# A change to a kernel

A Trainium2 kernel in Tile. Each change is traced through the code before it is run; then its result is given, and at the end why.

## The inputs

From the reference program:

~~~python
D_MODEL = 1024
BATCH = 1
SEQ = 512
DEPTH = 1
HEAD_DIM = 64
RWKV_HEADS = 8
RWKV_WIDTH = RWKV_HEADS * HEAD_DIM
ATT_Q_HEADS = 8
ATT_KV_HEADS = 2
ATT_GROUP = ATT_Q_HEADS // ATT_KV_HEADS
ATT_WIDTH = ATT_Q_HEADS * HEAD_DIM
KV_WIDTH = ATT_KV_HEADS * HEAD_DIM
WINDOW = 128
BLOCK = 128
DECAY_LORA = 32
ICLR_LORA = 32
GATE_LORA = 96
D_FF = 2816
N_BRANCH = 2
RMS_EPS = 1e-6
GN_EPS = 64e-5
RWKV_COLS = 3 * RWKV_WIDTH + DECAY_LORA + ICLR_LORA + GATE_LORA
ATT_COLS = ATT_WIDTH + 2 * KV_WIDTH
GATE_COLS = N_BRANCH * D_MODEL
IN_COLS = RWKV_COLS + ATT_COLS + GATE_COLS
kernel_name = "rwkv7_swa_sink_macaron_hybrid"
_first_inputs = setup_inputs
_narrow_inputs = setup_inputs
~~~

The reference program's inputs, by name, type and shape:

~~~text
x: float32 [1, 512, 1024]
ffn1_norm: float32 [1, 1024]
ffn1_w_gate: float32 [1, 1024, 2816]
ffn1_w_up: float32 [1, 1024, 2816]
ffn1_w_down: float32 [1, 2816, 1024]
mix_norm: float32 [1, 1024]
w_in: float32 [1, 1024, 4512]
rwkv_mu: float32 [1, 1696]
rwkv_w0: float32 [1, 512]
rwkv_w_lora_up: float32 [1, 32, 512]
rwkv_a0: float32 [1, 512]
rwkv_a_lora_up: float32 [1, 32, 512]
rwkv_g_lora_up: float32 [1, 96, 512]
rwkv_k_k: float32 [1, 512]
rwkv_k_a: float32 [1, 512]
rwkv_r_k: float32 [1, 8, 64]
rwkv_ln_w: float32 [1, 512]
rwkv_ln_b: float32 [1, 512]
attn_q_norm: float32 [1, 64]
attn_k_norm: float32 [1, 64]
attn_sinks: float32 [1, 8]
w_branch_rwkv: float32 [1, 512, 1024]
w_branch_attn: float32 [1, 512, 1024]
w_out: float32 [1, 1024, 1024]
ffn2_norm: float32 [1, 1024]
ffn2_w_gate: float32 [1, 1024, 2816]
ffn2_w_up: float32 [1, 1024, 2816]
ffn2_w_down: float32 [1, 2816, 1024]
final_norm: float32 [1, 1024]
~~~

## The kernel

This version passes the check below.

~~~python
from contextlib import ExitStack, contextmanager
import concourse.bass as bass
import concourse.tile as tile
from concourse import mybir
from concourse._compat import with_exitstack
from concourse.masks import make_identity
F32 = mybir.dt.float32
F32R = mybir.dt.float32r
U8 = mybir.dt.uint8
AF = mybir.ActivationFunctionType
ALU = mybir.AluOpType
AX = mybir.AxisListType
P = 128
T = 512
RW = 512
D = 1024
KT = D // P
DFF = 2816
FT = DFF // P
HALVES = ((0, 12), (12, 10))
HD = 64
C = 64
NCH = T // C
NB = T // P
DECAY = 0.6065306597126334
RMS_EPS = 1e-6
GN_EPS = 64e-5
NEG = -1.0e30
TINY = 1.0e-24
COL_R, COL_K, COL_V, COL_L = 0, 512, 1024, 1536
COL_Q, COL_AK, COL_AV, COL_GR, COL_GA = 1696, 2208, 2336, 2464, 3488
WU = 512
WB = {"a": (4, 4, 4), "b": (3, 3, 3)}
JOBS = ("k0 r0 v0 K V q0 k1 r1 v1 q1 g0 k2 r2 v2 g1 q2 g2 k3 r3 v3 g3 q3 "
        + " ".join([f"g{c}" for c in range(4, 16)] + [f"b{c}" for c in range(8)])).split()
STEPS = "p0 c p1 w0 a1 p2 w1 a2 p3 a3 w2 w3".split()
RATIO = 1.5
class InOrder:
    def __init__(self, tc, engine):
        self.tc, self.engine = tc, engine
    def __getattr__(self, name):
        f = getattr(self.engine, name)
        return lambda *a, **k: self.tc.keep_in_program_order(f(*a, **k))
class Interleaved:
    def __init__(self, pe, ahead):
        self.pe, self.ahead, self.credit = pe, ahead, 0.0
    def spend(self, ns):
        self.credit += RATIO * ns
        while self.credit > 0:
            self.credit -= next(self.ahead, 1e9)
    def matmul(self, out, lhsT, rhs, **k):
        self.pe.matmul(out, lhsT=lhsT, rhs=rhs, **k)
        self.spend(4 * max(_free(lhsT), _free(rhs)) / 2.4)
    def transpose(self, out, in_, ident):
        self.pe.transpose(out, in_, ident)
        self.spend(_free(in_) / 2.4)
def _free(a):
    n = 1
    for d in a.shape[1:]:
        n *= d
    return n
@with_exitstack
def hybrid_layer_kernel(
    ctx: ExitStack,
    tc: tile.TileContext,
    x, ffn1_norm, ffn1_w_gate, ffn1_w_up, ffn1_w_down, mix_norm, w_in,
    rwkv_mu, rwkv_w0, rwkv_w_lora_up, rwkv_a0, rwkv_a_lora_up, rwkv_g_lora_up,
    rwkv_k_k, rwkv_k_a, rwkv_r_k, rwkv_ln_w, rwkv_ln_b,
    attn_q_norm, attn_k_norm, attn_sinks,
    w_branch_rwkv, w_branch_attn, w_out,
    ffn2_norm, ffn2_w_gate, ffn2_w_up, ffn2_w_down, final_norm,
    out,
    dbg=None,
):
    nc = tc.nc
    v, s, g, pe, dma = nc.vector, nc.scalar, nc.gpsimd, nc.tensor, nc.sync
    ALLP = slice(0, P)
    const = ctx.enter_context(tc.tile_pool(name="const", bufs=1))
    big = ctx.enter_context(tc.tile_pool(name="big", bufs=1))
    wpool = ctx.enter_context(tc.tile_pool(name="wpool", bufs=4))
    gp = ctx.enter_context(tc.tile_pool(name="gp", bufs=1))
    dram = ctx.enter_context(tc.tile_pool(name="dram", bufs=1, space=bass.MemoryType.DRAM))
    cur = {}
    ps = ctx.enter_context(tc.tile_pool(name="ps", bufs=4, space=bass.MemoryType.PSUM))
    def debug(name, ap):
        if dbg is not None and name in dbg:
            dma.dma_start(out=dbg[name], in_=ap)
    BUFS = {"g": 10, "w": 10, "t": 4, "hl": 4, "sm": 2, "fs": 2, "pt": 2, "AR": 2, "UV": 2, "GT": 2, "X": 2, "Zq": 2, "GI": 2,
            "bv": 2, "qn": 2, "S": 3, "tb": 2, "gt": 1, "xt": 4, "P1": 1, "rq": 2, "rd": 2, "Z": 2, "YT": 2, "h": 24, "mg": 16, "o": 1}
    def slot(tag="g", shape=(P, T), dtype=F32, name=None):
        pool = gp if tag in ("g", "t", "hl", "sm", "fs", "gt") else cur["p"]
        return pool.tile(list(shape), dtype, tag=tag, name=name or tag, bufs=BUFS.get(tag, 1))
    @contextmanager
    def phase(name):
        with tc.tile_pool(name=name, bufs=1) as p_:
            cur["p"] = p_
            yield
    def psmm(st="a"):
        return ps.tile([P, T], F32, tag="mm" + st, name="mm", bufs=1)
    def pssm(st="a"):
        return ps.tile([P, T], F32, tag="sm" + st, name="sm", bufs=3)
    def load_raw(src, nk, nc_, st):
        raw = wpool.tile([P, WU], F32, tag="wr" + st, name="wr", bufs=WB[st][0])
        dma.dma_start(out=raw[:, :nk * nc_].rearrange("p (k c) -> p k c", c=nc_), in_=src)
        return raw
    def split_w(raw, nk, nc_, st):
        n = nk * nc_
        nb = WB[st]
        hi = wpool.tile([P, WU], F32R, tag="wh" + st, name="wh", bufs=nb[1])
        lo = wpool.tile([P, WU], F32R, tag="wl" + st, name="wl", bufs=nb[2])
        s.copy(out=hi[:, :n], in_=raw[:, :n])
        v.tensor_tensor(out=lo[:, :n], in0=raw[:, :n], in1=hi[:, :n].bitcast(F32), op=ALU.subtract)
        return (hi[:, :n].rearrange("p (k c) -> p k c", c=nc_),
                lo[:, :n].rearrange("p (k c) -> p k c", c=nc_))
    def load_cols(w, c0, ncols, k0=0, k1=KT, st="a", raws=None):
        r = []
        view = None if raws else w.rearrange("(k p) c -> p k c", p=P)
        step = WU // ncols
        for k in range(k0, k1, step):
            n = min(step, k1 - k)
            raw = raws.pop(0) if raws else load_raw(view[:, k:k + n, c0:c0 + ncols], n, ncols, st)
            hi, lo = split_w(raw, n, ncols, st)
            r += [(hi[:, i, :], lo[:, i, :]) for i in range(n)]
        return r
    def mm3(acc, lhs, rhs, first=True, last=True):
        n = len(lhs)
        for k in range(n):
            (ah, al), (bh, bl) = lhs[k], rhs[k]
            pe.matmul(acc, lhsT=ah, rhs=bh, start=(first and k == 0), stop=False)
            pe.matmul(acc, lhsT=ah, rhs=bl, start=False, stop=False)
            pe.matmul(acc, lhsT=al, rhs=bh, start=False, stop=(last and k == n - 1))
    def split(src, hi, lo):
        s.copy(out=hi, in_=src)
        v.tensor_tensor(out=lo, in0=src, in1=hi.bitcast(F32), op=ALU.subtract)
    ident = const.tile([P, P], F32, name="ident")
    make_identity(nc, ident)
    ones = const.tile([P, P], F32, name="ones")
    g.memset(ones, 1.0)
    bones = const.tile([P, P], F32, name="bones")
    g.memset(bones, 0.0)
    g.memset(bones[0:HD, 0:HD], 1.0)
    g.memset(bones[HD:P, HD:P], 1.0)
    eps_rms = const.tile([P, 1], F32, name="eps_rms")
    g.memset(eps_rms, RMS_EPS)
    ffn1 = phase("ffn1")
    ffn1.__enter__()
    xv = x[0].rearrange("(b p) d -> p b d", p=P)
    fn1 = slot("fn1", (P, P))
    dma.dma_start(out=fn1[0:KT, :], in_=ffn1_norm[0].rearrange("(n p) -> n p", p=P))
    xtok = []
    first = {}
    def load_x(j):
        t_ = slot("xt", (P, NB, 2 * P))
        dma.dma_start(out=t_, in_=xv[:, :, j * 2 * P:(j + 1) * 2 * P])
        xtok.append(t_)
    def load_first(which, w, u, st):
        view = w.rearrange("(k p) c -> p k c", p=P)
        first.setdefault(which, []).append(load_raw(view[:, 4 * u:4 * u + 4, 0:P], 4, P, st))
    load_x(0)
    load_first("g", ffn1_w_gate[0], 0, "a")
    load_x(1)
    load_first("u", ffn1_w_up[0], 0, "b")
    load_x(2)
    load_x(3)
    load_first("g", ffn1_w_gate[0], 1, "a")
    load_first("u", ffn1_w_up[0], 1, "b")
    vps = pssm()
    pe.transpose(vps[:, 0:KT], fn1[0:KT, :], ident[0:KT, 0:KT])
    fn1c = const.tile([P, KT], F32, name="fn1c")
    v.tensor_copy(out=fn1c, in_=vps[:, 0:KT])
    xT = [slot("g", name="xT") for k in range(KT)]
    x1d = dram.tile([D, T], F32, name="x1d")
    xh = [big.tile([P, T], F32R, name=f"xh{k}") for k in range(KT)]
    xl = [big.tile([P, T], F32R, name=f"xl{k}") for k in range(KT)]
    xhl = list(zip(xh, xl))
    rs = big.tile([P, T], F32, name="rs")
    def gain_split(k, src, gcol):
        a = s.activation(xh[k], src, AF.Copy, scale=gcol)
        return a, v.scalar_tensor_tensor(out=xl[k], in0=src, scalar=gcol, in1=xh[k].bitcast(F32),
                                         op0=ALU.mult, op1=ALU.subtract)
    ssq_acc = {}
    def ssq_add(k, src, e=None):
        sq = slot("t")
        s.activation(sq, src, AF.Square)
        if k == 0:
            ssq_acc["t"] = sq
        else:
            o = slot("t")
            e = e or (v if k in (1, 3, 5, 7) else g)
            e.tensor_tensor(out=o, in0=ssq_acc["t"], in1=sq, op=ALU.add)
            ssq_acc["t"] = o
    def newton(var, y0, o, tag="t", add=None):
        t_ = slot(tag)
        s.activation(t_, y0, AF.Square)
        if add is None:
            v.tensor_tensor(out=t_, in0=var, in1=t_, op=ALU.mult)
        else:
            v.scalar_tensor_tensor(out=t_, in0=var, scalar=add, in1=t_, op0=ALU.add, op1=ALU.mult)
        v.scalar_tensor_tensor(out=o, in0=t_, scalar=-3.0, in1=y0, op0=ALU.add, op1=ALU.mult)
    def rs_finish():
        p_ = pssm()
        pe.matmul(p_, lhsT=ones, rhs=ssq_acc["t"], start=True, stop=True)
        var = slot("t")
        s.activation(var, p_, AF.Identity, scale=1.0 / D, bias=eps_rms)
        y0 = slot("t")
        s.activation(y0, var, AF.Abs_reciprocal_sqrt)
        m_ = slot("t")
        newton(var, y0, m_)
        v.tensor_scalar(out=rs, in0=m_, scalar1=-0.5, scalar2=None, op0=ALU.mult)
    pe, v, s = (InOrder(tc, e) for e in (nc.tensor, nc.vector, nc.scalar))
    pgu = [pssm("a"), pssm("b")]
    wgu = [[], []]
    def first_split(j):
        wgu[j] += load_cols(None, 0, P, 0, 4, st="ab"[j], raws=first["gu"[j]])
    def first_mm(k):
        for j in (0, 1):
            mm3(pgu[j], wgu[j][k:k + 1], xhl[k:k + 1], first=(k == 0), last=(k + 1 == KT))
    for k in range(KT):
        p_ = psmm("ab"[k % 2])
        for b in range(NB):
            pe.transpose(p_[:, b * P:(b + 1) * P], xtok[k // 2][:, b, (k % 2) * P:(k % 2 + 1) * P], ident)
        if k % 2:
            s.copy(out=xT[k], in_=p_)
        else:
            v.tensor_copy(out=xT[k], in_=p_)
        started = gain_split(k, xT[k], fn1c[:, k:k + 1])
        if k in (0, 1, 3, 4):
            first_split(1 - k % 2 if k > 2 else k)
        if k > 1:
            first_mm(k - 2)
        if k == KT - 1:
            nextw = [load_cols(ffn1_w_gate[0], P, P), load_cols(ffn1_w_up[0], P, P, st="b")]
    for k in (KT - 2, KT - 1):
        first_mm(k)
    pe, v, s = nc.tensor, nc.vector, nc.scalar
    later = ExitStack()
    for i_ in started:
        later.enter_context(tc.issue_after(i_.ins))
    for k in range(KT):
        ssq_add(k, xT[k], v)
    rs_finish()
    cen = const.tile([P, HD], F32, name="cen")
    for h in (0, 1):
        v.tensor_scalar(out=cen[h * HD:(h + 1) * HD, :], in0=ident[h * HD:(h + 1) * HD, h * HD:(h + 1) * HD],
                        scalar1=-1.0 / HD, scalar2=None, op0=ALU.add)
    gmask = const.tile([P, 3, C], F32, name="gmask")
    g.memset(gmask, 1.0)
    for h in (0, 1):
        sl = gmask[h * HD:(h + 1) * HD]
        for a_, op_ in ((0, ALU.is_gt), (1, ALU.is_ge)):
            g.affine_select(out=sl[:, a_, :], in_=sl[:, a_, :], compare_op=op_, fill=0.0,
                            base=0, channel_multiplier=-1, pattern=[[1, C]])
    mcur = const.tile([P, P], F32, name="mcur")
    g.memset(mcur, 1.0)
    g.affine_select(out=mcur, in_=mcur, compare_op=ALU.is_ge, fill=0.0, base=0, channel_multiplier=-1,
                    pattern=[[1, P]])
    pprev = const.tile([P, P], U8, name="pprev")
    pf = slot("t")[:, 0:P]
    g.memset(pf, 1.0)
    g.affine_select(out=pf, in_=pf, compare_op=ALU.is_gt, fill=0.0, base=0, channel_multiplier=-1,
                    pattern=[[1, P]])
    v.tensor_copy(out=pprev, in_=pf)
    negs = const.tile([P, 1], F32, name="negs")
    g.memset(negs, NEG)
    smask = const.tile([P, NCH, C], F32, name="smask")
    g.memset(smask, 1.0)
    g.memset(smask[:, :, 0:1], 0.0)
    ctiny = const.tile([P, 1], F32, name="ctiny")
    g.memset(ctiny, -TINY)
    ctiny2 = const.tile([P, 1], F32, name="ctiny2")
    g.memset(ctiny2, TINY)
    eps_gn = const.tile([P, 1], F32, name="eps_gn")
    g.memset(eps_gn, GN_EPS)
    rows = {}
    vin = slot("vin", (P, P))
    g.memset(vin, 0.0)
    pos = 0
    def add_rows(name, ap, n):
        nonlocal pos
        g.dma_start(out=vin[pos:pos + n, 0:ap.shape[-1]], in_=ap)
        rows[name] = pos
        pos += n
    add_rows("mix_norm", mix_norm[0].rearrange("(n p) -> n p", p=P), 8)
    add_rows("ffn2_norm", ffn2_norm[0].rearrange("(n p) -> n p", p=P), 8)
    add_rows("mu", rwkv_mu[0, 0:1664].rearrange("(n p) -> n p", p=P), 13)
    add_rows("mug", rwkv_mu[:, 1600:1696], 1)
    for nm, ap in (("w0", rwkv_w0), ("a0", rwkv_a0), ("k_k", rwkv_k_k), ("k_a", rwkv_k_a),
                   ("ln_w", rwkv_ln_w), ("ln_b", rwkv_ln_b)):
        add_rows(nm, ap[0].rearrange("(n p) -> n p", p=P), 4)
    add_rows("r_k", rwkv_r_k[0].rearrange("(n h) d -> n (h d)", h=2), 4)
    for nm, ap in (("qn", attn_q_norm), ("kn", attn_k_norm)):
        g.dma_start(out=vin[pos:pos + 1, 0:HD], in_=ap)
        g.dma_start(out=vin[pos:pos + 1, HD:P], in_=ap)
        rows[nm] = pos
        pos += 1
    NV = pos
    def ffn_h(wg, wu, f0, nf, ahead=None):
        hh = []
        for f in range(f0, f0 + nf):
            pw = ahead.pop(0) if ahead else None
            if not pw:
                pw = [load_cols(wg, f * P, P), load_cols(wu, f * P, P, st="b")]
            if isinstance(pw[0], list):
                w, pw = pw, [pssm(), pssm("b")]
                for j in (0, 1):
                    mm3(pw[j], w[j], xhl)
            pg, pu = pw
            sg = slot("t")
            v.tensor_tensor(out=sg, in0=pg, in1=rs, op=ALU.mult)
            s.activation(sg, sg, AF.Silu)
            v.tensor_tensor(out=sg, in0=sg, in1=pu, op=ALU.mult)
            h_ = slot("h", dtype=F32R)
            l_ = slot("h", dtype=F32R)
            split(sg, h_, l_)
            hh.append((h_, l_))
        return hh
    rsh = slot("rsh")
    v.tensor_scalar(out=rsh, in0=rs, scalar1=0.5, scalar2=None, op0=ALU.mult)
    for hi_, (f0, nf) in enumerate(HALVES):
        hh = ffn_h(ffn1_w_gate[0], ffn1_w_up[0], f0, nf, [pgu, nextw] if hi_ == 0 else None)
        if hi_ == 0:
            later.close()
            vps = pssm()
            pe.transpose(vps[:, 0:P], vin, ident)
            vec = const.tile([P, NV], F32, name="vec")
            v.tensor_copy(out=vec, in_=vps[:, 0:NV])
            def col(name, i=0):
                return vec[:, rows[name] + i:rows[name] + i + 1]
            mu0 = rows["mu"]
            omu = const.tile([P, 14], F32, name="omu")
            v.tensor_scalar(out=omu, in0=vec[:, mu0:mu0 + 14], scalar1=-1.0, scalar2=1.0, op0=ALU.mult, op1=ALU.add)
            hkk = const.tile([P, 4], F32, name="hkk")
            v.tensor_scalar(out=hkk, in0=vec[:, rows["k_k"]:rows["k_k"] + 4], scalar1=0.5, scalar2=None, op0=ALU.mult)
            omka = const.tile([P, 4], F32, name="omka")
            v.tensor_scalar(out=omka, in0=vec[:, rows["k_a"]:rows["k_a"] + 4], scalar1=-1.0, scalar2=1.0,
                            op0=ALU.mult, op1=ALU.add)
            hlnw = const.tile([P, 4], F32, name="hlnw")
            v.tensor_scalar(out=hlnw, in0=vec[:, rows["ln_w"]:rows["ln_w"] + 4], scalar1=-0.5, scalar2=None, op0=ALU.mult)
            qkg = const.tile([P, 2], F32, name="qkg")
            v.tensor_tensor(out=qkg[:, 0:1], in0=col("qn"), in1=col("kn"), op=ALU.mult)
            v.tensor_scalar(out=qkg[:, 1:2], in0=qkg[:, 0:1], scalar1=-0.5 * HD ** -0.5, scalar2=None, op0=ALU.mult)
            sink = const.tile([P, 8], F32, name="sink")
            g.dma_start(out=sink, in_=attn_sinks.partition_broadcast(P) if len(attn_sinks.shape) == 1
                        else attn_sinks[0].partition_broadcast(P))
        for k in range(KT):
            pd = psmm("ab"[k % 2])
            mm3(pd, load_cols(ffn1_w_down[0], k * P, P, f0, f0 + nf, st="ab"[k % 2]), hh)
            t_ = slot("t")
            v.tensor_tensor(out=t_, in0=pd, in1=rsh, op=ALU.mult)
            v.tensor_tensor(out=xT[k], in0=xT[k], in1=t_, op=ALU.add)
            if hi_ == 1:
                gain_split(k, xT[k], col("mix_norm", k))
                ssq_add(k, xT[k])
                dma.dma_start(out=x1d[k * P:(k + 1) * P, :], in_=xT[k])
                debug(f"x1_{k}", xT[k])
    ffn1.__exit__(None, None, None)
    rs_finish()
    win = w_in[0]
    def evac_shift(p_, mi, o, n=P):
        pt = slot("pt", (P, T + 4))
        g.memset(pt[:, 0:1], 0.0)
        v.tensor_tensor(out=pt[:n, 1:T + 1], in0=p_[:n], in1=rs[:n], op=ALU.mult)
        s.activation(o[:n], pt[:n, 1:T + 1], AF.Copy, scale=omu[:n, mi:mi + 1])
        v.scalar_tensor_tensor(out=o[:n], in0=pt[:n, 0:T], scalar=vec[:n, mu0 + mi:mu0 + mi + 1],
                               in1=o[:n], op0=ALU.mult, op1=ALU.add)
        return o
    mix1 = phase("mix1")
    mix1.__enter__()
    rsc = slot("rsc", (P, 2, NB))
    prs = pssm("b")
    for b in range(NB):
        pe.transpose(prs[:, b * P:(b + 1) * P], rs[:, b * P:(b + 1) * P], ident)
    prv = prs.rearrange("p (b c) -> p b c", c=P)[:, :, 0]
    v.tensor_copy(out=rsc[:, 0, :], in_=prv)
    s.activation(rsc[:, 1, :], prv, AF.Square, scale=HD ** -0.5)
    lor = slot("GT", (P, 4, T), name="lor")
    wlo, glo, l0, l1 = (lor[:, a, :] for a in range(4))
    s.dma_start(out=wlo[0:32, :], in_=rwkv_w_lora_up[0])
    s.dma_start(out=wlo[32:64, :], in_=rwkv_a_lora_up[0])
    s.dma_start(out=glo[0:96, :], in_=rwkv_g_lora_up[0])
    lod = dram.tile([3, RW, T], F32, name="lod")
    lw = load_cols(win, COL_L, 192)
    p0 = pssm()
    mm3(p0, [(a[:, 0:P], b[:, 0:P]) for a, b in lw], xhl)
    evac_shift(p0, 12, l0, HD)
    p1 = pssm("b")
    mm3(p1, [(a[:, HD:HD + P], b[:, HD:HD + P]) for a, b in lw], xhl)
    evac_shift(p1, 13, l1, 96)
    s.activation(l0[0:32], l0[0:32], AF.Tanh)
    s.activation(l1[0:96], l1[0:96], AF.Sigmoid)
    gd = dram.tile([2 * D, T], F32, name="gd")
    COLS = {"k": COL_K, "r": COL_R, "v": COL_V, "q": COL_Q, "K": COL_AK, "V": COL_AV, "g": COL_GR, "b": 0}
    SHIFT = {"k": 4, "r": 0, "v": 8}
    done = {}
    def finish(what, p_):
        c, i = what[0], int(what[1:] or 0)
        if c == "b":
            t_ = slot("g")
            dma.dma_start(out=t_, in_=gd[(KT + i) * P:(KT + i + 1) * P, :])
            s.activation(t_, t_, AF.Sigmoid)
            v.tensor_tensor(out=t_, in0=t_, in1=p_, op=ALU.mult)
            m2s.append(t_)
            return
        if c in SHIFT:
            o = evac_shift(p_, SHIFT[c] + i, slot("g"))
        elif c == "q":
            o = slot("w", name="qn")
            s.copy(out=o, in_=p_)
        else:
            o = slot("gt" if c == "g" else "w")
            v.tensor_tensor(out=o, in0=p_, in1=rs, op=ALU.mult)
            if c == "g":
                dma.dma_start(out=gd[i * P:(i + 1) * P, :], in_=o)
        done[what] = o
    yas = []
    m2s = []
    def dense_stream():
        units = [(j, u) for j in range(len(JOBS)) for u in ((0,) if JOBS[j][0] == "b" else (0, 1))]
        ws = []
        for n, (j, u) in enumerate(units):
            while len(ws) <= min(n + 2, len(units) - 1):
                j2, u2 = units[len(ws)]
                c, i = JOBS[j2][0], int(JOBS[j2][1:] or 0)
                ws.append(load_cols(w_branch_attn[0] if c == "b" else win, COLS[c] + i * P, P, 4 * u2, 4 * u2 + 4,
                                    st="ab"[j2 % 2]))
            c = JOBS[j][0]
            if u == 0:
                p_ = psmm("ab"[j % 2])
            if c == "b" and not yas:
                load_yas()
            last = u == (0 if c == "b" else 1)
            for k in range(4):
                mm3(p_, ws[n][k:k + 1], (yas if c == "b" else xhl)[4 * u + k:4 * u + k + 1], first=(u + k == 0),
                    last=(last and k == 3))
                yield 640.0
            if last:
                finish(JOBS[j], p_)
                yield 0.0
    def load_yas():
        for i in range(4):
            o = slot("t")
            dma.dma_start(out=o, in_=yd_[(4 + i) * P:(5 + i) * P, :])
            h_, l_ = (slot("w", dtype=F32R, name="yas") for _ in (0, 1))
            split(o, h_, l_)
            yas.append((h_, l_))
    dense = dense_stream()
    sp = Interleaved(pe, dense)
    def need(what):
        while what not in done:
            next(dense)
        return done.pop(what)
    st = [None] * 4
    for i in range(4):
        cs = slice(i * P, (i + 1) * P)
        for kind, (w_, l_, k0, k1) in enumerate(((wlo, l0, 0, 32), (wlo, l0, 32, 64), (glo, l1, 0, 96))):
            pz = pssm()
            sp.matmul(pz, lhsT=w_[k0:k1, cs], rhs=l_[k0:k1], start=True, stop=True)
            o = slot("g")
            if kind == 2:
                s.copy(out=o, in_=pz)
            else:
                s.activation(o, pz, AF.Sigmoid, bias=col(("w0", "a0")[kind], i))
            dma.dma_start(out=lod[kind, cs, :], in_=o)
    P1s = [slot("P1", (P, NCH, C))]
    for a_ in P1s:
        g.memset(a_, 0.0)
    def lod_load(kind, i):
        o = slot("g")
        dma.dma_start(out=o, in_=lod[kind, i * P:(i + 1) * P, :])
        return o
    yd_ = dram.tile([D, T], F32, name="yd_")
    def prep(i, km, rm, vm):
        sg = lod_load(0, i)
        av = lod_load(1, i)
        AR = slot("AR", (P, NCH, 2, C))
        c3 = lambda ap: ap.rearrange("p (n c) -> p n c", c=C)
        sc = slot("g")
        v.tensor_tensor_scan(out=sc, data0=smask.rearrange("p n c -> p (n c)"), data1=sg, initial=0.0,
                             op0=ALU.mult, op1=ALU.add)
        eM = slot("hl", (P, NCH))
        s.activation(eM, c3(sc)[:, :, 31], AF.Exp, scale=-DECAY)
        dc = slot("g")
        v.tensor_tensor(out=c3(dc), in0=c3(sc), in1=c3(sc)[:, :, 31:32].broadcast_to([P, NCH, C]),
                        op=ALU.subtract)
        v.tensor_tensor(out=sg, in0=dc, in1=sg, op=ALU.subtract)
        E1, E2, E3 = sg, sc, dc
        s.activation(E1, sg, AF.Exp, scale=-DECAY)
        s.activation(E2, dc, AF.Exp, scale=-DECAY)
        s.activation(E3, dc, AF.Exp, scale=DECAY)
        q = slot("hl", (P, NCH), name="qn")
        v.tensor_tensor(out=q[:, 0:NCH - 1], in0=eM[:, 1:NCH], in1=c3(E2)[:, 0:NCH - 1, C - 1], op=ALU.mult)
        sq = slot("t")
        s.activation(sq, km, AF.Square, scale=col("k_k", i))
        pss = pssm()
        sp.matmul(pss, lhsT=bones, rhs=sq, start=True, stop=True)
        var = slot("t")
        s.activation(var, pss, AF.Relu, bias=ctiny)
        y0 = slot("t")
        s.activation(y0, var, AF.Abs_reciprocal_sqrt, bias=ctiny2)
        m_ = slot("t")
        newton(var, y0, m_, add=TINY)
        nkk = slot("t")
        v.scalar_tensor_tensor(out=nkk, in0=km, scalar=hkk[:, i:i + 1], in1=m_, op0=ALU.mult, op1=ALU.mult)
        v.tensor_tensor(out=AR[:, :, 0, :], in0=c3(nkk), in1=c3(E1), op=ALU.mult)
        BK = slot("BK", (P, NCH, 3, C))
        v.scalar_tensor_tensor(out=nkk, in0=nkk, scalar=-1.0, in1=av, op0=ALU.mult, op1=ALU.mult)
        v.tensor_tensor(out=BK[:, :, 1, :], in0=c3(nkk), in1=c3(E3), op=ALU.mult)
        s.activation(av, av, AF.Identity, scale=col("k_a", i), bias=omka[:, i:i + 1])
        v.tensor_tensor(out=km, in0=km, in1=av, op=ALU.mult)
        v.tensor_tensor(out=BK[:, :, 0, :], in0=c3(km), in1=c3(E3), op=ALU.mult)
        s.copy(out=BK[:, :, 2, :], in_=BK[:, :, 0, :])
        v.tensor_tensor(out=AR[:, :, 1, :], in0=c3(rm), in1=c3(E2), op=ALU.mult)
        v.scalar_tensor_tensor(out=rm, in0=rm, scalar=col("r_k", i), in1=km, op0=ALU.mult, op1=ALU.mult)
        pb = pssm()
        sp.matmul(pb, lhsT=bones, rhs=rm, start=True, stop=True)
        bv = slot("bv")
        v.tensor_tensor(out=bv, in0=pb, in1=vm, op=ALU.mult)
        GT = slot("GT", (P, NCH, 2, 192))
        gm = gmask.rearrange("p a c -> p (a c)").unsqueeze(1).broadcast_to([P, 2, 192])
        for n in range(0, NCH, 2):
            for h, lo_ in ((0, 1), (1, 0)):
                hs = slice(h * HD, (h + 1) * HD)
                pg = pssm()[:, 0:384].rearrange("p (m c) -> p m c", m=2)
                for m in (0, 1):
                    bk = BK[hs, n + m, lo_:lo_ + 2, :]
                    sp.matmul(pg[:, m, 0:2 * C], lhsT=bk, rhs=AR[hs, n + m, :, :], start=True, stop=True)
                    sp.transpose(pg[:, m, 2 * C:3 * C], bk.rearrange("p a c -> p (a c)"), ident[hs, hs])
                v.tensor_tensor(out=GT[:, n:n + 2, h, :], in0=pg, in1=gm, op=ALU.mult)
        pvv = pssm()
        for n in range(NCH):
            ns = slice(n * C, (n + 1) * C)
            sp.matmul(pvv[HD:P, ns], lhsT=vm[0:HD, ns], rhs=cen[0:HD, :], start=True, stop=True)
            sp.matmul(pvv[0:HD, ns], lhsT=vm[HD:P, ns], rhs=cen[HD:P, :], start=True, stop=True)
        UV = slot("UV", (P, NCH, 2, C))
        s.copy(out=UV[HD:P, :, 0, :], in_=c3(pvv)[HD:P])
        v.tensor_copy(out=UV[0:HD, :, 1, :], in_=c3(pvv)[0:HD])
        return dict(AR=AR, GT=GT, UV=UV, q=q, bv=bv)
    def blocks(t, b, i, j):
        base = t[:, i * b:(i + 1) * b, j * b:(j + 1) * b]
        ap = [list(q_) for q_ in base.ap]
        return bass.AP(tensor=base.tensor, offset=base.offset, ap=[ap[0], [2 * b * 17, 8 // b], ap[1], ap[2]])
    def bmm(o, a_, b_, pr, n, b):
        pv_ = pr[:, 0:n * b ** 3].rearrange("p (m s c u) -> p m s c u", m=n, s=b, c=b)
        sh = [HD, b, b, b]
        for m in range(n):
            v.tensor_tensor(out=pv_[:, m], in0=a_[:, m].unsqueeze(2).broadcast_to(sh),
                            in1=b_[:, m].rearrange("p u c -> p c u").unsqueeze(1).broadcast_to(sh), op=ALU.mult)
        v.tensor_reduce(out=o, in_=pv_, axis=AX.X, op=ALU.add)
    def solve(st):
        GT = st["GT"]
        GI = slot("GI", (P, NCH, C))
        g.memset(GI, 0.0)
        U = slot("U", (HD, 16, 16))
        Y = slot("Y", (HD, 16, 16))
        Yf = Y.rearrange("p s u -> p (s u)")
        Uf = U.rearrange("p s u -> p (s u)")
        g.memset(Y, 0.0)
        g.memset(Yf[:, 0:256:17], 1.0)
        ud = dram.tile([2, HD, NCH, HD], F32, name="ud", bufs=2)
        yd = dram.tile([HD, 16, 16], F32, name="yd", bufs=2)
        for h in (0, 1):
            dma.dma_start(out=ud[h], in_=GT[h * HD:(h + 1) * HD, :, h, 0:HD])
        bl = [(h, d) for h in (0, 1) for d in range(4)]
        for h, d in bl:
            p0 = h * 32 + d * 8
            dma.dma_start(out=U[p0:p0 + 8],
                          in_=ud[h, d * 16:(d + 1) * 16, :, d * 16:(d + 1) * 16].rearrange("s n u -> n s u"))
        v.tensor_copy(out=Yf[:, 1:256:34], in_=Uf[:, 1:256:34])
        for b in (2, 4, 8):
            pr = slot("pr", (HD, 512))
            V = slot("V", (HD, 64))[:, 0:8 * b].rearrange("p (m s c) -> p m s c", s=b, c=b)
            bmm(V, blocks(Y, b, 0, 0), blocks(U, b, 0, 1), pr, 8 // b, b)
            bmm(blocks(Y, b, 0, 1), V, blocks(Y, b, 1, 1), pr, 8 // b, b)
        dma.dma_start(out=yd, in_=Y)
        for h, d in bl:
            p0 = h * 32 + d * 8
            r0 = h * HD + d * 16
            dma.dma_start(out=GI[r0:r0 + 16, :, d * 16:(d + 1) * 16], in_=yd[p0:p0 + 8].rearrange("n s c -> s n c"))
        st["GI"] = GI
    def wkv(i, st):
        AR, GT, UV, GI, q = st["AR"], st["GT"], st["UV"], st["GI"], st["q"]
        HS = (slice(0, HD), slice(HD, P))
        OS = (slice(HD, P), slice(0, HD))
        YT = slot("YT", (P, NCH, C))
        v.transpose(YT, GI)
        half = lambda t, j: t.rearrange("p n (d e c) -> p n d e c", d=2, e=2)[:, :, :, j, :]
        YTh, GIh, P1 = half(YT, 0), half(GI, 1), P1s[0]
        p1 = pssm()[:, 0:256].rearrange("p (n d c) -> p n d c", d=2, c=16)
        for n in range(NCH):
            for h in (0, 1):
                sp.matmul(p1[HS[h], n], lhsT=GT[HS[h], n, h, 0:C], rhs=YTh[HS[h], n], start=True, stop=True)
        P1h = half(P1, 0)
        for d in (0, 1):
            s.copy(out=P1h[:, :, d, :], in_=p1[:, :, d, :])
        p2 = pssm()[:, 0:256].rearrange("p (n d c) -> p n d c", d=2, c=16)
        for n in range(NCH):
            for h in (0, 1):
                sp.matmul(p2[HS[h], n], lhsT=P1[HS[h], n, :], rhs=GIh[HS[h], n], start=True, stop=True)
        v.tensor_tensor(out=GIh, in0=p2, in1=GIh, op=ALU.add)
        Y1T = slot("YT")
        Y1Tv = Y1T[:, 0:256].rearrange("p (n c) -> p n c", c=32)
        v.transpose(Y1Tv[0:32], GI[0:32, :, 0:32])
        v.transpose(Y1Tv[64:96], GI[64:96, :, 0:32])
        p1 = pssm()
        for n in range(NCH):
            for h in (0, 1):
                r0 = h * HD
                sp.matmul(p1[r0:r0 + HD, n * 32:(n + 1) * 32], lhsT=GT[r0:r0 + 32, n, h, 0:64],
                          rhs=Y1Tv[r0:r0 + 32, n, :], start=True, stop=True)
        P1 = slot("YT")
        s.copy(out=P1[:, 0:256], in_=p1[:, 0:256])
        p2 = pssm()
        for n in range(NCH):
            for h in (0, 1):
                r0 = h * HD
                sp.matmul(p2[r0:r0 + 32, n * 32:(n + 1) * 32], lhsT=P1[r0 + 32:r0 + HD, n * 32:(n + 1) * 32],
                          rhs=GI[r0 + 32:r0 + HD, n, 32:64], start=True, stop=True)
        p2v = p2[:, 0:256].rearrange("p (n c) -> p n c", c=32)
        v.tensor_copy(out=GI[0:32, :, 32:64], in_=p2v[0:32])
        s.copy(out=GI[64:96, :, 32:64], in_=p2v[64:96])
        for h in (0, 1):
            g.tensor_copy(out=GT[HS[h], :, h, 0:C], in_=AR[HS[h], :, 0, :])
        py = pssm()
        for n in range(NCH):
            ns = slice(n * C, (n + 1) * C)
            last = n == NCH - 1
            pc = pssm()
            px, pu, pz = (pc[:, j * C:(j + 1) * C] for j in range(3))
            for h in (0, 1):
                ks_ = slice(0, P) if n else OS[h]
                sp.matmul(px[HS[h]], lhsT=GT[ks_, n, h, 0:C], rhs=UV[ks_, n, h, :], start=True, stop=True)
            X = slot("X", (P, C))
            s.copy(out=X, in_=px)
            if n > 0:
                if not last:
                    Zq = slot("Zq", (P, C))
                    for h in (0, 1):
                        g.tensor_scalar(out=Zq[HS[h]], in0=UV[HS[h], n, h, :], scalar1=q[HS[h], n:n + 1], scalar2=None,
                                        op0=ALU.mult)
                for h in (0, 1):
                    sp.matmul(py[HS[h], ns], lhsT=UV[HS[h], n, h, :], rhs=AR[HS[h], n, 1, :], start=True, stop=False)
            for h in (0, 1):
                sp.matmul(pu[HS[h]], lhsT=GI[HS[h], n, :], rhs=X[HS[h]], start=True, stop=True)
            v.tensor_copy(out=UV[HS[0], n, 0, :], in_=pu[HS[0]])
            s.copy(out=UV[HS[1], n, 1, :], in_=pu[HS[1]])
            if not last:
                for h in (0, 1):
                    sp.matmul(pz[HS[h]], lhsT=GT[:, n, h, 2 * C:3 * C], rhs=UV[:, n, h, :], start=True, stop=True)
                for h in (0, 1):
                    if n == 0:
                        v.tensor_scalar(out=UV[HS[h], 1, h, :], in0=pz[HS[h]], scalar1=q[HS[h], 0:1], scalar2=None,
                                        op0=ALU.mult)
                    else:
                        v.scalar_tensor_tensor(out=UV[HS[h], n + 1, h, :], in0=pz[HS[h]], scalar=q[HS[h], n:n + 1],
                                               in1=Zq[HS[h]], op0=ALU.mult, op1=ALU.add)
            for h in (0, 1):
                sp.matmul(py[HS[h], ns], lhsT=UV[:, n, h, :], rhs=GT[:, n, h, C:2 * C], start=(n == 0), stop=True)
        gl = lod_load(2, i)
        ysb = slot("o")
        s.copy(out=ysb, in_=py)
        sq = slot("t")
        s.activation(sq, py, AF.Square)
        pv_ = pssm()
        sp.matmul(pv_, lhsT=bones, rhs=sq, start=True, stop=True)
        var = slot("t")
        s.activation(var, pv_, AF.Identity, scale=1.0 / HD, bias=eps_gn)
        y0 = slot("t")
        s.activation(y0, var, AF.Abs_reciprocal_sqrt)
        m_ = slot("t")
        newton(var, y0, m_)
        v.tensor_tensor(out=ysb, in0=ysb, in1=m_, op=ALU.mult)
        v.tensor_scalar(out=ysb, in0=ysb, scalar1=hlnw[:, i:i + 1], scalar2=col("ln_b", i),
                        op0=ALU.mult, op1=ALU.add)
        v.tensor_tensor(out=ysb, in0=ysb, in1=st["bv"], op=ALU.add)
        v.tensor_tensor(out=ysb, in0=ysb, in1=gl, op=ALU.mult)
        debug(f"yr{i}", ysb)
        if i < 3:
            dma.dma_start(out=yd_[i * P:(i + 1) * P, :], in_=ysb)
        return ysb
    def qk_norm(x_, gcol, o):
        sq = slot("w", name="tb")
        s.activation(sq, x_, AF.Square)
        pss = pssm("b")
        sp.matmul(pss, lhsT=bones, rhs=sq, start=True, stop=True)
        var = slot("w", name="tb")
        s.activation(var, pss, AF.Identity, scale=1.0 / HD, bias=eps_rms)
        y0 = slot("w", name="tb")
        s.activation(y0, var, AF.Abs_reciprocal_sqrt)
        newton(var, y0, y0, "w")
        v.scalar_tensor_tensor(out=o, in0=x_, scalar=gcol, in1=y0, op0=ALU.mult, op1=ALU.mult)
    def att_kv(kraw, vT):
        kn = kraw
        qk_norm(kraw, qkg[:, 1:2], kn)
        ks = slot("w", name="ks")
        for h in (0, 1):
            dma.dma_start(out=ks[h * HD:(h + 1) * HD, :], in_=kn[(1 - h) * HD:(2 - h) * HD, :])
        pvt = pssm("b")
        for b in range(NB):
            sp.transpose(pvt[:, b * P:(b + 1) * P], vT[:, b * P:(b + 1) * P], ident)
        vtok = slot("w", name="vtok")
        s.copy(out=vtok, in_=pvt)
        vtv = vtok.rearrange("p (b c) -> p b c", c=P)
        return (kn, ks), vtv
    def att_q(qr):
        sq = slot("w", name="tb")
        s.activation(sq, qr, AF.Square)
        pq = pssm("b")[:, 0:2 * NB].rearrange("p (b h) -> p b h", h=2)
        for b in range(NB):
            sp.matmul(pq[:, b, :], lhsT=sq[:, b * P:(b + 1) * P], rhs=bones[:, 0:P:HD], start=True, stop=True)
        rq = slot("rq", (P, 4, NB, 2))
        var, y0, t0, o = (rq[:, j] for j in range(4))
        v.tensor_tensor(out=var, in0=pq, in1=rsc[:, 1, :].unsqueeze(2).broadcast_to([P, NB, 2]), op=ALU.mult)
        v.tensor_scalar(out=var, in0=var, scalar1=RMS_EPS, scalar2=None, op0=ALU.add)
        s.activation(y0, var, AF.Abs_reciprocal_sqrt)
        v.tensor_tensor(out=t0, in0=y0, in1=y0, op=ALU.mult)
        v.tensor_tensor(out=t0, in0=t0, in1=var, op=ALU.mult)
        v.tensor_scalar(out=t0, in0=t0, scalar1=-0.5, scalar2=1.5, op0=ALU.mult, op1=ALU.add)
        v.tensor_tensor(out=o, in0=t0, in1=y0, op=ALU.mult)
        v.tensor_tensor(out=o, in0=o, in1=rsc[:, 0, :].unsqueeze(2).broadcast_to([P, NB, 2]), op=ALU.mult)
        return qr, o
    def att(i, q_, kd, vtv):
        qn, rq = q_
        kv = i // 2
        po = pssm("b")
        for h in (0, 1):
            hq = 2 * i + h
            hs = slice(h * HD, (h + 1) * HD)
            S = slot("w", name="S")
            Sv = S.rearrange("p (b c) -> p b c", c=P)
            for b2 in (0, 1):
                pS = pssm("b")
                pSv = pS.rearrange("p (b a c) -> p b a c", b=2, a=2)
                for bb in (0, 1):
                    b = 2 * b2 + bb
                    qs = qn[hs, b * P:(b + 1) * P]
                    if b == 0:
                        sp.matmul(pSv[:, 0, 1, :], lhsT=qs, rhs=kd[(kv + h) % 2][hs, 0:P], start=True, stop=True)
                    else:
                        sp.matmul(pSv[:, bb, :, :], lhsT=qs, rhs=kd[(kv + h) % 2][hs, (b - 1) * P:(b + 1) * P],
                                  start=True, stop=True)
                s.copy(out=Sv[:, 2 * b2:2 * b2 + 2, :], in_=pSv[:, :, 1, :])
                for bb in (0, 1):
                    b = 2 * b2 + bb
                    v.copy_predicated(out=Sv[:, b, :], mask=pprev, data=negs.broadcast_to([P, P]) if b == 0 else pSv[:, bb, 0, :])
            sm = slot("sm", (P, 4, 8))
            mx, nm, es, dn = (sm[:, a, 0:4] for a in range(4))
            v.tensor_reduce(out=mx, in_=Sv, axis=AX.X, op=ALU.max)
            v.tensor_tensor(out=mx, in0=mx, in1=rq[:, :, h], op=ALU.mult)
            v.tensor_scalar(out=nm, in0=mx, scalar1=sink[:, hq:hq + 1], scalar2=-1.0, op0=ALU.max, op1=ALU.mult)
            for b in range(NB):
                s.activation(Sv[:, b, :], Sv[:, b, :], AF.Exp, scale=rq[:, b, h:h + 1], bias=nm[:, b:b + 1],
                             accum_out=dn[:, b:b + 1])
            s.activation(es, nm, AF.Exp, bias=sink[:, hq:hq + 1])
            v.tensor_tensor(out=dn, in0=dn, in1=es, op=ALU.add)
            v.reciprocal(out=dn, in_=dn)
            v.tensor_tensor(out=Sv, in0=Sv, in1=dn.unsqueeze(2).broadcast_to([P, NB, P]), op=ALU.mult)
            pT = pssm("b")
            for b in range(NB):
                sp.transpose(pT[:, b * P:(b + 1) * P], Sv[:, b, :], ident)
            pTv = pT.rearrange("p (b c) -> p b c", c=P)
            Pc, Pp = slot("w", name="Pc"), slot("w", name="Pp")
            v.tensor_tensor(out=Pc.rearrange("p (b c) -> p b c", c=P), in0=pTv,
                            in1=mcur.unsqueeze(1).broadcast_to([P, NB, P]), op=ALU.mult)
            v.tensor_tensor(out=Pp[:, 0:3 * P], in0=pT[:, P:4 * P], in1=Pc[:, P:4 * P], op=ALU.subtract)
            for b in range(NB):
                bs = slice(b * P, (b + 1) * P)
                sp.matmul(po[hs, bs], lhsT=vtv[:, b, kv * HD:(kv + 1) * HD], rhs=Pc[:, bs],
                          start=True, stop=(b == 0))
                if b > 0:
                    sp.matmul(po[hs, bs], lhsT=vtv[:, b - 1, kv * HD:(kv + 1) * HD], rhs=Pp[:, (b - 1) * P:b * P],
                              start=False, stop=True)
        o = slot("w", name="ya")
        s.copy(out=o, in_=po)
        dma.dma_start(out=yd_[(4 + i) * P:(5 + i) * P, :], in_=o)
        debug(f"ya{i}", o)
    for what in STEPS:
        i = int(what[1:] or 0)
        if what[0] == "p":
            st[i] = prep(i, *(need(c + str(i)) for c in "krv"))
            solve(st[i])
        elif what[0] == "w":
            y3 = wkv(i, st[i])
        else:
            if what == "c":
                kvs = att_kv(need("K"), need("V"))
            att(i, att_q(need(f"q{i}")), *kvs)
    for _ in dense:
        pass
    for i in range(4):
        o = y3
        if i < 3:
            o = slot("t")
            dma.dma_start(out=o, in_=yd_[i * P:(i + 1) * P, :])
        split(o, xh[i], xl[i])
    mix1.__exit__(None, None, None)
    with phase("mix2"):
        mg = []
        for k in range(KT):
            m1 = slot("g")
            dma.dma_start(out=m1, in_=gd[k * P:(k + 1) * P, :])
            s.activation(m1, m1, AF.Sigmoid)
            sx = "ab"[k % 2]
            pr_ = psmm(sx)
            mm3(pr_, load_cols(w_branch_rwkv[0], k * P, P, 0, 4, st=sx), xhl[0:4])
            v.tensor_tensor(out=m1, in0=m1, in1=pr_, op=ALU.mult)
            v.tensor_tensor(out=m1, in0=m1, in1=m2s[k], op=ALU.add)
            h_ = slot("mg", dtype=F32R)
            l_ = slot("mg", dtype=F32R)
            split(m1, h_, l_)
            mg.append((h_, l_))
        acc = [[slot("g", name="acc") for _ in (0, 1)] for b in range(NB)]
        for k in range(KT):
            p_ = psmm("ab"[k % 2])
            mm3(p_, load_cols(w_out[0], k * P, P, st="ab"[k % 2]), mg)
            xk = slot("t")
            dma.dma_start(out=xk, in_=x1d[k * P:(k + 1) * P, :])
            v.tensor_tensor(out=xk, in0=xk, in1=p_, op=ALU.add)
            debug(f"x2_{k}", xk)
            gain_split(k, xk, col("ffn2_norm", k))
            ssq_add(k, xk)
            pt_ = pssm()
            for b in range(NB):
                pe.transpose(pt_[:, b * P:(b + 1) * P], xk[:, b * P:(b + 1) * P], ident)
            for b in range(NB):
                s.copy(out=acc[b][k // 4][:, (k % 4) * P:(k % 4 + 1) * P], in_=pt_[:, b * P:(b + 1) * P])
    rs_finish()
    prc = pssm()
    for b in range(NB):
        pe.transpose(prc[:, b * P:(b + 1) * P], rs[:, b * P:(b + 1) * P], ident)
    rcol = const.tile([P, NB], F32, name="rcol")
    v.tensor_scalar(out=rcol, in0=prc.rearrange("p (b c) -> p b c", c=P)[:, :, 0], scalar1=0.5, scalar2=None,
                    op0=ALU.mult)
    ffn2 = phase("ffn2")
    ffn2.__enter__()
    fnb = slot("fnb", (P, D))
    s.dma_start(out=fnb, in_=final_norm[0].partition_broadcast(P))
    fs = const.tile([P, NB, 8], F32, name="fs")
    ov = out[0].rearrange("(b p) d -> p b d", p=P)
    for hi_, (f0, nf) in enumerate(HALVES):
        hh = ffn_h(ffn2_w_gate[0], ffn2_w_up[0], f0, nf)
        for dh in (0, 1):
            wd = []
            for f in range(nf):
                wd += load_cols(ffn2_w_down[0], dh * 512, 512, f0 + f, f0 + f + 1, st="ab"[f % 2])
            pds = ([psmm(), psmm("b"), pssm(), pssm("b")] if dh == 0
                   else [pssm(), pssm("b"), pssm(), pssm("b")])
            end = hi_ == 1 and dh == 1
            nt = 6 if end else 0
            def down(f, b):
                bs = slice(b * P, (b + 1) * P)
                mm3(pds[b], [(a[:, bs], c[:, bs]) for a, c in hh[f:f + 1]], wd[f:f + 1],
                    first=(f == 0), last=(f + 1 == nf))
            for f in range(nf - nt):
                for b in range(NB):
                    down(f, b)
            for b in range(NB):
                for f in range(nf - nt, nf):
                    down(f, b)
                a_ = acc[b][dh]
                v.scalar_tensor_tensor(out=a_, in0=pds[b], scalar=rcol[:, b:b + 1], in1=a_, op0=ALU.mult, op1=ALU.add)
                if hi_ == 1 and dh == 0:
                    j_ = slot("t")
                    s.activation(j_, a_, AF.Square, scale=1.0 / 32, accum_out=fs[:, b, 0:1])
                    v.tensor_scalar(out=fs[:, b, 1:2], in0=fs[:, b, 0:1], scalar1=RMS_EPS, scalar2=None, op0=ALU.add)
                    v.tensor_tensor(out=a_, in0=a_, in1=fnb[:, 0:512], op=ALU.mult)
                if end:
                    m0, m1, y0, va, t0, t1, r_ = (fs[:, b, j:j + 1] for j in range(1, 8))
                    j_ = slot("t")
                    s.activation(j_, a_, AF.Square, scale=1.0 / 32, accum_out=m1)
                    s.activation(y0, m1, AF.Abs_reciprocal_sqrt, bias=m0)
                    v.tensor_tensor(out=va, in0=m1, in1=m0, op=ALU.add)
                    v.tensor_scalar(out=t0, in0=y0, scalar1=y0, scalar2=va, op0=ALU.mult, op1=ALU.mult)
                    v.tensor_scalar(out=t1, in0=t0, scalar1=-0.5, scalar2=1.5, op0=ALU.mult, op1=ALU.add)
                    v.tensor_tensor(out=r_, in0=t1, in1=y0, op=ALU.mult)
                    s.activation(acc[b][0], acc[b][0], AF.Copy, scale=r_)
                    s.dma_start(out=ov[:, b, 0:512], in_=acc[b][0])
                    v.scalar_tensor_tensor(out=a_, in0=a_, scalar=r_, in1=fnb[:, 512:1024], op0=ALU.mult, op1=ALU.mult)
                    dma.dma_start(out=ov[:, b, 512:1024], in_=a_)
    ffn2.__exit__(None, None, None)
_INS = ["x", "ffn1_norm", "ffn1_w_gate", "ffn1_w_up", "ffn1_w_down", "mix_norm", "w_in", "rwkv_mu", "rwkv_w0",
        "rwkv_w_lora_up", "rwkv_a0", "rwkv_a_lora_up", "rwkv_g_lora_up", "rwkv_k_k", "rwkv_k_a", "rwkv_r_k",
        "rwkv_ln_w", "rwkv_ln_b", "attn_q_norm", "attn_k_norm", "attn_sinks", "w_branch_rwkv", "w_branch_attn",
        "w_out", "ffn2_norm", "ffn2_w_gate", "ffn2_w_up", "ffn2_w_down", "final_norm"]
_OUTS = [((1, 512, 1024), "float32")]
def kernel(**inputs):
    import numpy as _np
    import concourse.bacc as _bacc
    import concourse.tile as _tile
    from concourse import mybir as _mybir
    from concourse.bass_utils import run_bass_kernel_spmd as _run
    nc = _bacc.Bacc("TRN2", target_bir_lowering=False, num_devices=1)
    arrays, args = {}, []
    for name in _INS:
        a = _np.ascontiguousarray(inputs[name])
        arrays[f"in_{name}_dram"] = a
        args.append(nc.dram_tensor(f"in_{name}_dram", a.shape, _mybir.dt.from_np(a.dtype), kind="ExternalInput").ap())
    for i, (shape, dtype) in enumerate(_OUTS):
        dt = _mybir.dt.from_np(_np.dtype(dtype))
        args.append(nc.dram_tensor(f"out_{i}_dram", shape, dt, kind="ExternalOutput").ap())
    with _tile.TileContext(nc) as tc:
        hybrid_layer_kernel(tc, *args)
    r = _run(nc, [arrays], core_ids=[0])
    got = tuple(r.results[0][f"out_{i}_dram"] for i in range(len(_OUTS)))
    return got[0]
~~~

## The check

Each version is built for the chip and then run in the instruction-level simulator with its race detector on. The run must end, and the outputs must be finite and agree with the reference within bounds. A version can fail by a data race, a semaphore race, a deadlock, NaN or inf, wrong values, a read of memory that it has not written, or a refusal by the build. The simulator fills memory that was never written with NaN and refuses most reads of bytes that still belong to an earlier tile. Tile gives a tile its slot at its first write; tiles of one tag take their slots in the order in which the code first writes them, while other ready work may be reordered; a deadlock over slots is found when the kernel is built.

## Change 1, to the kernel above

~~~diff
--- before.py
+++ after.py
@@ -34,7 +34,7 @@
 JOBS = ("k0 r0 v0 K V q0 k1 r1 v1 q1 g0 k2 r2 v2 g1 q2 g2 k3 r3 v3 g3 q3 "
         + " ".join([f"g{c}" for c in range(4, 16)] + [f"b{c}" for c in range(8)])).split()
 STEPS = "p0 c p1 w0 a1 p2 w1 a2 p3 a3 w2 w3".split()
-RATIO = 1.5
+RATIO = 1.8
 class InOrder:
     def __init__(self, tc, engine):
         self.tc, self.engine = tc, engine
~~~

### Trace

1. One hunk: `RATIO` goes from 1.5 to 1.8. It is read only in `Interleaved.spend`, `self.credit += RATIO * ns`. No instruction, shape, operand or engine changes. What moves is the point at which `dense_stream` work is traced among the `sp.matmul` and `sp.transpose` calls. Touched tags: `wra/wha/wla`, `wrb/whb/wlb`, PSUM `mma/mmb`, in `finish` the tags `g` (10 slots), `w` (10), `gt`, `pt`, and in `load_yas` `t` and `w`; DRAM `gd`, `yd_`.

2. Stream cost. A non-`b` job yields 8 × 640 = 5120, a `b` job 2560. JOBS has 22 + 12 = 34 non-`b` jobs, 174080 in all, then 8 `b` jobs. An fp32 `sp.matmul` spends 4 × max(free)/2.4: 853 at 512, 213 at 128, 107 at 64, 427 at 256.

3. Spend per step, before RATIO.
- LoRA loop: 12 × 853 = 10240.
- `prep`: 2 × 853 + 16 × (213 + 53) + 16 × 107 = 7680.
- `att_kv`: 853 + 4 × 53 = 1067.
- `att_q` plus `att`: 853 + 2 × (213 + 3 × 427 + 213 + 7 × 213) = 7253.
- `wkv`: two blocks of 16 × 107, one of 16 × 107, one of 16 × 53 give 5973. The chunk loop has `px` 16, `py` 14, `pu` 16, `pz` 14, `py` 16 = 76 × 107 = 8107. The closing matmul is 853. Total 14933.

4. Cumulative spend at the end of each step: LoRA 10240, p0 17920, c 26240, p1 33920, w0 48853, a1 56107, p2 63787, w1 78720, a2 85973, p3 93653, a3 100907, w2 115840, w3 130773.

5. `need` advances `dense` without charging credit, so does it add free progress? At 1.8 the positions are 18432 after LoRA (k0, r0, v0 need 15360), 32256 after p0 (q0 done at 30720), 47232 after c (v1 at 46080), 87935 after w0 (q1 at 51200), 100992 after a1 (v2 at 71680), 141696 after w1 (q2 at 81920), 154752 after a2 (v3 at 102400, q3 at 112640). Every `need` finds its job done, so position is 1.8 × spend, rounded up to one yield.

6. When does `load_yas` run? It runs at `if c == "b" and not yas`, once the position passes 174080. At 1.5 that needs spend of about 116053, less a few free yields, near the end of w2 and well after a3 ends at 100907. At 1.8 it needs 174080 / 1.8 = 96711. Step a3 spans 93653 to 100907. After `att_q` the spend is 94507, and head 0 runs to 97707: scores end at 96000, transposes at 96213, and the `po` matmuls take it from 96213 to 97707. So `load_yas` is traced during head 0 of `att(3)`, with a margin of about 4200 to the end of a3.

7. Who has written the bytes that `load_yas` reads? It loops `dma.dma_start(out=o, in_=yd_[(4 + i) * P:(5 + i) * P, :])` for i = 0..3. Rows 512–895 were stored by `att(0..2)`. Rows 896–1023 are written only at the end of `att(3)` by `dma.dma_start(out=yd_[(4 + i) * P:(5 + i) * P, :], in_=o)`, which is traced after the read. Dependencies come from the tile access history, so the load precedes the store as a write-after-read pair. The load fetches never-written DRAM, which the simulator fills with NaN. If the read went through, `split` would put it in `yas[3]`, and every `b` job's `mm3` would spread it to `m2s`, `mg` and the output.

8. Is there a slot deadlock on `w`? At that point the live tiles are `kn`, `ks`, `vtok`, q3, `Pc`, `Pp` (6; `S` is released after the transposes). The 8 `yas` tiles stay until b7. `yas` 0 and 1 take four slots, making 10. The fifth tile waits. `Pc` and `Pp` of head 0 free after their `po` matmuls, if those can be scheduled past the stalled b0 work, and `yas[2]` takes the two slots. `yas[3]` then needs two more. The remaining holders are q3, `kn`/`ks` and `vtok`, with the first four `yas`. Head 0 with kv = 1 uses `kd[1]` = `ks`, and head 1 uses `kd[0]` = `kn`, so `ks` is free after the head 0 scores. The live count before `load_yas` is therefore 5: `kn`, `vtok`, q3, `Pc`, `Pp`.

9. Recount with 5. Five `yas` tiles fit at once, and the release of `Pc` and `Pp` admits two more. Now 7 `yas` plus `kn`, `vtok` and q3 hold all 10 slots. The eighth `yas` tile must be written before head 1's `S`, since tiles of one tag are first written in code order. `kn` and q3 free only after head 1's score matmuls. Those write `pS` in `smb` (3 slots, with `po` holding one). `po` is live, and both b2 tiles fit in the other two once `pT` frees. If those matmuls are hoisted, q3 and `kn` free, the eighth `yas` and `S` take the slots, and then `Pc` and `Pp` need two. Holders are 8 `yas`, `vtok` and `S`; `S` frees after its transposes, giving `Pc` a slot, but `Pp` reads `Pc` and needs another. The `yas` tiles free only after b7, which needs eight `g` slots for `m2s` tiles first written in code order among later tiles. b1 onward are traced across head 1 and w2, and late b jobs follow `g` tiles of w2. Those depend on little from a3: `gl` of w2 comes at spend 115000, after b7 ends at (174080 + 20480) / 1.8 = 108089. The b chain can therefore finish without head 1, and the cycle opens if the scheduler reorders. `vtok` is not needed to free first.

10. Ranking. A deadlock over `w` slots is possible at build, but step 9 shows an escape through reordering, with the `yas[3]` load independent of head 1. The read of `yd_` rows 896–1023 before their store holds on every schedule. It is expected to surface as an unwritten read or as NaN; the forecast is the unwritten read.

Verdict before the run: it reads memory that it has not written, or goes out of bounds (chance of passing: 3 in 100).

### Result

The version produced NaN or inf.

~~~text
NonfiniteError: yd__3383 has 65536 nan elements, 100%
~~~

## Trying a fix

Step 7 found it: the 65536 NaN elements, 100% of the read, in `yd__3383` are the 128 × 512 of rows 896–1023, loaded before their store. A repair can hold `load_yas` until `att(3)` has traced that store; waiting in `dense_stream` keeps `RATIO = 1.8`.

~~~diff
--- before.py
+++ after.py
@@ -428,4 +428,6 @@
                 p_ = psmm("ab"[j % 2])
             if c == "b" and not yas:
+                while "a3" not in done:
+                    yield 640.0
                 load_yas()
             last = u == (0 if c == "b" else 1)
@@ -773,4 +775,5 @@
         s.copy(out=o, in_=po)
         dma.dma_start(out=yd_[(4 + i) * P:(5 + i) * P, :], in_=o)
+        done[f"a{i}"] = True
         debug(f"ya{i}", o)
     for what in STEPS:
~~~

All four `yd_` stores now precede their loads, so each load waits on data. Idle yields consume credit and cause no later burst; the final drain finds `a3` set. The `b` jobs move into w2, where eight `m2s` tiles plus one `gl` take 9 of 10 `g` slots and the eight `yas` tiles fit in `w` once `att(3)` releases its own. The earlier trace is unchanged and already built, so a new deadlock is unlikely. Chance of passing: 90 in 100.

The patched version passed the check.

The pass confirms that holding `load_yas` until `att(3)` has traced its store removes the NaN; the patched version was not run on a chip. The patch cures the fault and keeps `RATIO = 1.8`. It gives up the `b` work that would be interleaved in the rest of a3. Another place to mend is the wait inside `load_yas`: rows for i = 0..2 are stored before a3 and could load earlier. That was not tried, and those `yas` tiles would hold `w` slots while a3 still needs its own.

## Why change 1 failed

A DRAM tile's load waits only for stores traced before it. The rule comes from the tile access history, and nothing in `if c == "b" and not yas` tied the load to the end of `att(3)`. At 1.5 only the pacing arithmetic protected these lines: the stream reached its first `b` job after a3.

The code settles harm on a chip (not run): stale DRAM would feed `yas[3]`, every `b` job, `m2s` and the output.

The trace in hindsight. Steps 6 and 7 decided it. The unwritten read surfaced as the NaN fill in `yd_`, so the forecast of step 10 and the verdict named the wrong form: the run failed on NaN, not on a refused read.

Step 6 left the free yields at 1.5 uncounted. `need` takes ten free yields (3 for q0, 7 up to v1, 6400 in all), giving about 111790, some 4050 before w2 ends. Step 8's count "6" was corrected in that step to 5.

Step 9's escape rested on a guess about scheduler reordering. Its "late b jobs follow `g` tiles of w2" is false: the only `g` tile that `wkv` itself takes is `gl`, traced at about 115000, after b7 ends at 108089. Its "can therefore finish without head 1" is false by its own count: `kn`, `vtok`, q3 and eight `yas` tiles make 11, so the eighth `yas` tile needs a slot that is freed only after the score matmuls of head 1. The failing version built and ran, so no `w` slot deadlock arose; the patched version has none either.

To carry over. When a pacing constant changes how far an interleaved generator advances, compute the trace position of each DRAM load in the generator and compare it with the position of the store in the main stream. A load traced before its store does not wait for that store, so the code has to trace the store first, by an explicit guard or by a pace that ensures it.
